# A change to a kernel

A Trainium2 kernel in Tile for eight cores. Each change is traced through the code before it is run; then its result is given, and at the end why.

## The inputs

From the reference program:

~~~python
D_MODEL = 1024
BATCH = 1
SEQ = 512
DEPTH = 2
HEAD_DIM = 64
DIFF_HEADS = 4
DIFF_VDIM = 2 * HEAD_DIM
SB_HEADS = 8
DIFF_WIDTH = DIFF_HEADS * DIFF_VDIM
SB_WIDTH = SB_HEADS * HEAD_DIM
MIX_WIDTH = DIFF_WIDTH + SB_WIDTH
DIFF_QK = DIFF_HEADS * 2 * HEAD_DIM
SB_QK = SB_HEADS * HEAD_DIM
IN_WIDTH = 2 * DIFF_QK + DIFF_WIDTH + 2 * SB_QK + SB_WIDTH
Q_BLOCK = 128
PEER_HEADS = 8
N_KEYS = 128
N_EXPERTS = N_KEYS * N_KEYS
PEER_TOPK = 16
HALF_Q = 128
QUERY_DIM = 2 * HALF_Q
TOKEN_CHUNK = 128
DEEPNORM_ALPHA = (2.0 * DEPTH) ** 0.25
DEEPNORM_BETA = (8.0 * DEPTH) ** -0.25
LN_EPS = 1e-5
RMS_EPS = 1e-5
kernel_name = "hymba_diff_stickbreak_peer_deepnorm"
_drawn_inputs = setup_float32
def setup_float32(seed: int = 0) -> dict:
    key = jax.random.key(0)
    ks = jax.random.split(key, 16)
    f32 = jnp.float32
    beta = DEEPNORM_BETA
    col_scale = np.concatenate([np.ones(2 * DIFF_QK), np.full(DIFF_WIDTH, beta),
                                np.ones(2 * SB_QK), np.full(SB_WIDTH, beta)]).astype(np.float32)
    x = jax.random.normal(ks[0], (BATCH, SEQ, D_MODEL), f32)
    w_in = jax.random.normal(ks[1], (DEPTH, D_MODEL, IN_WIDTH), f32) * (D_MODEL ** -0.5) * jnp.asarray(col_scale)
    lam_q1 = 0.1 * jax.random.normal(ks[2], (DEPTH, HEAD_DIM), f32)
    lam_k1 = 0.1 * jax.random.normal(ks[3], (DEPTH, HEAD_DIM), f32)
    lam_q2 = 0.1 * jax.random.normal(ks[4], (DEPTH, HEAD_DIM), f32)
    lam_k2 = 0.1 * jax.random.normal(ks[5], (DEPTH, HEAD_DIM), f32)
    subln_g = 1.0 + 0.02 * jax.random.normal(ks[6], (DEPTH, DIFF_VDIM), f32)
    w_o = jax.random.normal(ks[7], (DEPTH, MIX_WIDTH, D_MODEL), f32) * (MIX_WIDTH ** -0.5) * beta
    ln1_g = 1.0 + 0.02 * jax.random.normal(ks[8], (DEPTH, D_MODEL), f32)
    ln1_b = 0.02 * jax.random.normal(ks[9], (DEPTH, D_MODEL), f32)
    w_query = jax.random.normal(ks[10], (DEPTH, D_MODEL, PEER_HEADS * QUERY_DIM), f32) * (D_MODEL ** -0.5)
    sub_keys = jax.random.normal(ks[11], (DEPTH, PEER_HEADS, 2, N_KEYS, HALF_Q), f32) * (HALF_Q ** -0.5)
    expert_u = jax.random.normal(ks[12], (DEPTH, N_EXPERTS, D_MODEL), f32) * (D_MODEL ** -0.5) * beta
    expert_v = jax.random.normal(ks[13], (DEPTH, N_EXPERTS, D_MODEL), f32) * beta
    ln2_g = 1.0 + 0.02 * jax.random.normal(ks[14], (DEPTH, D_MODEL), f32)
    ln2_b = 0.02 * jax.random.normal(ks[15], (DEPTH, D_MODEL), f32)
    return {"x": x, "w_in": w_in, "lam_q1": lam_q1, "lam_k1": lam_k1, "lam_q2": lam_q2,
            "lam_k2": lam_k2, "subln_g": subln_g, "w_o": w_o, "ln1_g": ln1_g, "ln1_b": ln1_b,
            "w_query": w_query, "sub_keys": sub_keys, "expert_u": expert_u, "expert_v": expert_v,
            "ln2_g": ln2_g, "ln2_b": ln2_b}
def setup_float32(seed=0):
    import zlib
    import numpy as np
    out = dict(_drawn_inputs(seed))
    spreads = {}
    factors = {'lam_q2': 3.183, 'subln_g': 5.009}
    for name, (base, spread) in spreads.items():
        noise = np.random.default_rng([zlib.crc32(name.encode()), seed]).standard_normal(out[name].shape)
        drawn = base * np.exp(spread * noise) if base else spread * noise
        out[name] = __import__('jax').numpy.asarray(drawn.astype(out[name].dtype))
    for name, factor in factors.items():
        out[name] = (out[name] * factor).astype(out[name].dtype)
    return out
def setup_inputs():
    return {k: jnp.asarray(v).astype(jnp.bfloat16) for k, v in setup_float32(0).items()}
~~~

## The kernel

This version passes the check below.

~~~python
import math
import ml_dtypes
import numpy as np
import concourse.bass as bass
import concourse.tile as tile
from concourse import mybir
F32 = mybir.dt.float32
BF16 = mybir.dt.bfloat16
I32 = mybir.dt.int32
ALU = mybir.AluOpType
AF = mybir.ActivationFunctionType
AX = mybir.AxisListType
RG = [list(range(8))]
ALL8 = ("core_a", "core_b", "hbm")
DEPTH = 2
ALPHA = (2.0 * DEPTH) ** 0.25
EPS = 1e-5
NEG = -1.0e30
OFFS = 1.0 / 64.0
N2 = 14 * 5
NCAND = 32 + N2
def input_shard_spec():
    return {
        "w_query": (None, None, ALL8),
        "sub_keys": (None, ALL8, None, None, None),
        "expert_u": (None, ALL8, None),
        "expert_v": (None, ALL8, None),
    }
def _bf(a):
    return np.asarray(a, dtype=np.float32).astype(ml_dtypes.bfloat16)
def kernel(tc: tile.TileContext, ins: dict, outs: list) -> None:
    nc = tc.nc
    out = outs[0]
    x_d, w_in_d, w_o_d = ins["x"], ins["w_in"], ins["w_o"]
    wq_d, sk_d, u_d, v_d = ins["w_query"], ins["sub_keys"], ins["expert_u"], ins["expert_v"]
    r = np.arange(128)
    ident_np = np.eye(128)
    tri_np = np.where(r[:, None] >= r[None, :], -1.0, 0.0)
    m01_np = np.where(r[None, :] > r[:, None], 1.0, 0.0)
    negT_np = np.where(r[None, :] > r[:, None], 0.0, NEG)
    negD_np = np.where(r[None, :] <= r[:, None], 0.0, NEG)
    iota_np = np.broadcast_to(r[None, :], (128, 128))
    cbf = np.concatenate(
        [ident_np, tri_np, m01_np, negT_np, negD_np, iota_np,
         np.full((128, 128), -1.0), np.full((128, 128), 1.0 / 1024), np.full((128, 128), 1.0 / 128)], axis=1)
    cbf_t = nc.inline_tensor(_bf(cbf), name="cbf")
    slopes = [2.0 ** (-8.0 * (i + 1) / 4) for i in range(4)]
    t = np.arange(512)
    aug = np.zeros((4, 2, 4, 512), np.float32)
    for h in range(4):
        aug[h, 0] = np.stack([np.ones(512), t % 128, np.ones(512), t - t % 128])
        aug[h, 1] = np.stack([slopes[h] * (t % 128), -slopes[h] * np.ones(512),
                              slopes[h] * (t - t % 128), -slopes[h] * np.ones(512)])
    aug_t = nc.inline_tensor(_bf(aug), name="augt")
    iota7_t = nc.inline_tensor(np.broadcast_to((np.arange(512) % 128).astype(np.int32)[None], (128, 512)).copy(),
                               name="iota7")
    pid = nc.sync.partition_id()
    import contextlib
    es = contextlib.ExitStack()
    with es:
        cp = es.enter_context(tc.sbuf_pool(name="cp", bufs=1))
        big = es.enter_context(tc.sbuf_pool(name="big", bufs=1))
        wk = es.enter_context(tc.sbuf_pool(name="wk", bufs=1))
        wk3 = es.enter_context(tc.sbuf_pool(name="wk3", bufs=3))
        wk2 = es.enter_context(tc.sbuf_pool(name="wk2", bufs=2))
        pp = es.enter_context(tc.tile_pool(name="pp", bufs=8, space=bass.MemoryType.PSUM))
        def ps(shape, dt=F32, name="ps"):
            return pp.tile(shape, dt, tag="ps", name=name)
        ones_w = big.tile([128, 1024], BF16, tag="v5", name="ones_w")
        nc.vector.memset(ones_w[:, 0:512], 1.0)
        xt = big.tile([128, 4, 1024], BF16, tag="gs0", name="xload")
        cb = cp.tile([128, 9 * 128], BF16, name="cb")
        nc.scalar.dma_start(out=cb[:, 0:128], in_=cbf_t[:, 0:128])
        def load_x(q):
            nc.sync.dma_start(out=xt[:, q, :], in_=x_d[0, q * 128:(q + 1) * 128, :])
        load_x(0)
        load_x(1)
        nc.scalar.dma_start(out=cb[:, 128:1152], in_=cbf_t[:, 128:1152])
        nc.scalar.dma_start(out=xt[:, 2, :], in_=x_d[0, 256:384, :])
        ident, tri, m01, negT, negD, iota, negones, ones_d, ones_v = [cb[:, i * 128:(i + 1) * 128] for i in range(9)]
        def load_win(l, on=None):
            wqk = big.tile([128, 8, 2, 128], BF16, tag="wqk", name="wqk")
            wv = big.tile([128, 8, 192], BF16, tag="wv", name="wv")
            src = w_in_d[l].rearrange("(k p) n -> p k n", p=128)
            for j, (o0, o1) in enumerate(((1536, 2048), (0, 512))):
                d_ = nc.sync.dma_start(out=wqk[:, :, j, 0:64], in_=src[:, :, bass.ds(pid * 64 + o0, 64)])
                if on is not None:
                    gate(d_, on)
                nc.sync.dma_start(out=wqk[:, :, j, 64:128], in_=src[:, :, bass.ds(pid * 64 + o1, 64)])
            nc.sync.dma_start(out=wv[:, :, 0:128], in_=src[:, :, bass.ds((pid // 2) * 128 + 1024, 128)])
            nc.sync.dma_start(out=wv[:, :, 128:192], in_=src[:, :, bass.ds(pid * 64 + 2560, 64)])
            return wqk, wv
        def load_wo(l, on=None):
            wo = big.tile([128, 8, 1024], BF16, tag="wo", name="wo")
            yield wo
            for c in (4, 5, 6, 7, 0, 1, 2, 3):
                d_ = nc.sync.dma_start(out=wo[:, c, :], in_=w_o_d[l, c * 128:c * 128 + 128, :])
                if on is not None:
                    gate(d_, on)
                yield
        def load_wq(l, on=None):
            wq = big.tile([128, 8, 256], BF16, tag="wq", name="wq")
            d_ = nc.sync.dma_start(out=wq[:], in_=wq_d[l].rearrange("(k p) n -> p k n", p=128))
            if on is not None:
                gate(d_, on)
            sk = wk.tile([128, 2, 128], BF16, tag="sk", name="sk")
            d_ = nc.sync.dma_start(out=sk[:], in_=sk_d[l, 0].rearrange("p n c -> n p c"))
            if on is not None:
                gate(d_, on)
            return wq, sk
        def load_row(src, l, i, on=None):
            t_ = big.tile([128, 1024], BF16, tag="v%d" % i, name="v%d" % i)
            d_ = nc.sync.dma_start(out=t_[:], in_=src[l, i * 128:(i + 1) * 128, :])
            if on is not None:
                gate(d_, on)
            return t_
        def gate(ins_, on):
            tc.add_manual_dep(ins_.ins, on.ins.name, mybir.DependencyInfo(mybir.DependencyClass.Sync, mybir.DependencyReason.DATA),
                              reason="bulk load behind an exchange")
        qa = wk.tile([68, 512], BF16, name="qa")
        ka = wk.tile([68, 512], BF16, name="ka")
        nc.sync.dma_start(out=qa[64:68, :], in_=aug_t[bass.ds(pid // 2, 1), 0].rearrange("o a b -> (o a) b"))
        nc.sync.dma_start(out=ka[64:68, :], in_=aug_t[bass.ds(pid // 2, 1), 1].rearrange("o a b -> (o a) b"))
        win = load_win(0)
        lamv = wk.tile([128, 4, 2, 64], BF16, tag="ptT", name="lamv")
        for i, n in enumerate(("lam_q1", "lam_k1", "lam_q2", "lam_k2")):
            nc.sync.dma_start(out=lamv[:, i, :, :], in_=ins[n][:, :].unsqueeze(0).broadcast_to([128, 2, 64]))
            if i == 1:
                load_x(3)
        wq, sk = load_wq(0)
        wo_src = iter(load_wo(0))
        wo = next(wo_src)
        xown = big.tile([64, 1024], BF16, tag="gr0", name="xown")
        nc.sync.dma_start(out=xown[0:32, :], in_=x_d[0, bass.ds(pid * 32, 32), :])
        nc.sync.dma_start(out=xown[32:64, :], in_=x_d[0, bass.ds(pid * 32 + 256, 32), :])
        lnp = wk.tile([66, 128], BF16, name="lnp")
        for i, n in enumerate(("ln1_g", "ln1_b", "ln2_g", "ln2_b")):
            nc.sync.dma_start(out=lnp[16 * i:16 * i + 16, :], in_=ins[n][:, :].rearrange("l (k p) -> (l k) p", p=128))
            if i % 2:
                next(wo_src)
        next(wo_src)
        nc.sync.dma_start(out=lnp[64:66, :], in_=ins["subln_g"][:, :])
        for _ in wo_src:
            pass
        un = [load_row(u_d, 0, i) for i in range(1)]
        un_at = [22.5] * 1
        iota7 = cp.tile([128, 128], I32, name="iota7s")
        nc.sync.dma_start(out=iota7[:], in_=iota7_t[:, 0:128])
        epsb = cp.tile([128, 1], F32, name="epsb")
        nc.vector.memset(epsb[:], EPS)
        dm = cp.tile([1, 1], F32, name="dm")
        def preload(func, ap):
            nc.scalar.activation(dm[:], ap, func, scale=0.0, bias=epsb[0:1, :])
        lnT = cp.tile([128, 66], F32, name="lnT")
        neglam = cp.tile([128, 2], F32, name="neglam")
        subg = cp.tile([128, 2], F32, name="subg")
        def lam_params():
            lprod = wk.tile([128, 2, 2, 64], F32, tag="selF", name="lprod")
            nc.gpsimd.tensor_tensor(lprod[:], lamv[:, 0::2], lamv[:, 1::2], ALU.mult)
            lsum = wk.tile([128, 2, 2], F32, name="lsum")
            nc.vector.tensor_reduce(lsum[:], lprod[:], AX.X, ALU.add)
            lexp = wk.tile([128, 2, 2], F32, name="lexp")
            nc.scalar.activation(lexp[:], lsum[:], AF.Exp)
            nc.vector.tensor_tensor(neglam[:], lexp[:, 1, :], lexp[:, 0, :], ALU.subtract)
            for l in range(DEPTH):
                li = 0.8 - 0.6 * math.exp(-0.3 * l)
                nc.vector.tensor_scalar(neglam[:, l:l + 1], neglam[:, l:l + 1], -li, None, ALU.add)
        def ln_params():
            lnp_ps = ps([128, 66], BF16, "lnp_ps")
            nc.tensor.transpose(out=lnp_ps[:], in_=lnp[:], identity=ident[0:66, 0:66])
            nc.vector.tensor_copy(lnT[:], lnp_ps[:])
            for l in range(DEPTH):
                li = 0.8 - 0.6 * math.exp(-0.3 * l)
                nc.vector.tensor_scalar(subg[:, l:l + 1], lnT[:, 64 + l:65 + l], 1.0 - li, None, ALU.mult)
        def lnparam(which, l):
            return lnT[:, which * 16 + l * 8:which * 16 + l * 8 + 8]
        def exchange(dst, src, pattern, a2a, **sz):
            with tc.collective(replica_groups=RG, shared_outs=[dst], sems=1) as cc:
                (recv,) = cc.sems
                kw = {"rearrange" if a2a else "repeat": pattern, "sizes": sz or None}
                inc = cc.remote_dma_broadcast_einops(dst, src, remote_sem=recv, **kw)
                cc.wait_inc(recv, inc, acquire=[dst])
        def keep_warm(n):
            w = ps([128, 512], F32, "warm")
            for _ in range(n):
                nc.tensor.matmul(w[:], ones_w[:, 0:128], ones_w[:, 0:512], start=True, stop=True)
        chains, clock = [], [0.0]
        def spawn(gen, prio, wait=0.0):
            chains.append([prio, len(chains), clock[0] + wait, gen])
        def run():
            while chains:
                ready = [c for c in chains if c[2] <= clock[0] + 1e-9]
                if not ready:
                    clock[0] = min(c[2] for c in chains)
                    continue
                c = min(ready, key=lambda c: (c[0], c[1]))
                try:
                    dur, lat = next(c[3])
                    clock[0] += dur
                    c[2] = clock[0] + lat
                except StopIteration:
                    chains.remove(c)
        IR, H1, VP = [], [None], {0: [], 1: []}
        XM, XF, AV, UT, VT, WF, KEYQ, UQ, UN = {}, {}, {}, {}, {}, {}, {}, {}, {}
        WIN, WO, ON = {0: win}, {0: wo}, {"xt": None}
        done = {}
        h = cp.tile([128, 2, 8, 32], F32, name="h")
        soff = {0: [0, 256], 1: [384, 640, 896, 1152]}
        poff = [0, 128, 384, 768]
        def more_u(on, i0, i1):
            for i in range(i0, i1):
                un.append(load_row(u_d, 0, i, on))
                un_at.append(clock[0] + 0.8 * (i - i0) + (9.0 if i < 7 else 4.5))
        def new_xt(kind, a):
            return big.tile([128, 8, 8, 32], BF16, tag="X%s%d" % (kind, a), name="X%s%d" % (kind, a))
        def gather(dst, xo):
            exchange(dst[:].rearrange("p r k t -> p r (k t)"), xo[:].rearrange("p k t -> p (k t)"), "R p f -> S p R f", False)
        def norm(l, a, ap, gi, res, last=False):
            h1 = wk2.tile([128, 8, 32], F32, tag="h1", name="h1")
            hb = wk.tile([128, 8, 32], BF16, tag="hb", name="hb")
            H1[0] = nc.vector.scalar_tensor_tensor(h1[:].rearrange("p k t -> p (k t)"),
                                                   h[:, a].rearrange("p k t -> p (k t)"), ALPHA, ap, ALU.mult, ALU.add)
            nc.scalar.activation(hb[:], h1[:], AF.Copy)
            slow = l == 0 and a == 1
            yield 0.0, 2.2 if slow else 1.2
            mean = ps([128, 32], F32, "mean")
            for k in range(8):
                nc.tensor.matmul(mean[:], ones_d, hb[:, k, :], start=(k == 0), stop=(k == 7))
            c = wk.tile([128, 8, 32], F32, tag="c", name="c")
            sq = wk.tile([128, 8, 32], BF16, tag="sq", name="sq")
            nc.vector.tensor_tensor(c[:], h1[:], mean[:].unsqueeze(1).broadcast_to([128, 8, 32]), ALU.subtract)
            nc.scalar.activation(sq[:], c[:], AF.Square)
            yield 0.4, 2.8 if slow else 1.2
            var = ps([128, 32], F32, "var")
            for k in range(8):
                nc.tensor.matmul(var[:], ones_d, sq[:, k, :], start=(k == 0), stop=(k == 7))
            cg = wk.tile([128, 8, 32], F32, tag="cg", name="cg")
            nc.vector.tensor_tensor(cg[:], c[:], lnparam(gi, l).unsqueeze(2).broadcast_to([128, 8, 32]), ALU.mult)
            rstd = wk.tile([128, 32], F32, tag="rstd", name="rstd")
            nc.scalar.activation(rstd[:], var[:], AF.Abs_reciprocal_sqrt, bias=epsb[:])
            xo = wk2.tile([128, 8, 32], BF16, tag="xo", name="xo")
            bb = lnparam(gi + 1, l).unsqueeze(2).broadcast_to([128, 8, 32])
            nc.vector.tensor_tensor(cg[:], cg[:], rstd[:].unsqueeze(1).broadcast_to([128, 8, 32]), ALU.mult)
            nc.vector.tensor_tensor(xo[:], cg[:], bb, ALU.add)
            res.append((xo, cg, bb, rstd))
        def keep_residual(a, res):
            xo, cg, bb, rstd = res[0]
            nc.gpsimd.tensor_tensor(h[:, a], cg[:], bb, ALU.add)
        def front(l, a):
            X = XM[l, a]
            if a == 0:
                att = big.tile([128, 6912], BF16, tag="att", name="att")
                AV[l] = (att[:, 0:1280], att[:, 1280:2560], att[:, 2560:3072], att[:, 3072:3584],
                         att[:, 3584:4352].rearrange("p (q n) -> p q n", q=4), att[:, 4352:5632], att[:, 5632:6912])
            wqk, wv = WIN[l]
            sp, ww, qs, ks, vtok, P, PT = AV[l]
            cs = slice(256 * a, 256 * a + 256)
            for j, (dq_, dk_) in enumerate(((qs, ks), (qa, ka))):
                pq = ps([128, 256], F32, "pq")
                for k in range(8):
                    nc.tensor.matmul(pq[:], wqk[:, k, j, :], X[:, :, k, :], start=(k == 0), stop=(k == 7))
                if j == 0:
                    nc.vector.tensor_scalar(dq_[0:64, cs], pq[0:64, :], 0.125, None, ALU.mult)
                    nc.vector.tensor_copy(dk_[0:64, cs], pq[64:128, :])
                else:
                    nc.scalar.activation(dq_[0:64, cs], pq[0:64, :], AF.Copy, scale=0.125)
                    nc.scalar.activation(dk_[0:64, cs], pq[64:128, :], AF.Copy)
                yield 1.05, 0.0
            nk = 2 * a + 2
            so = soff[a]
            ns = [256] * (nk - 1) + [128]
            zb = [ps([128, 512], F32, "zb") for _ in range(a + 1)]
            z = [zb[kb // 2][:, 256 * (kb % 2):256 * (kb % 2) + ns[kb]] for kb in range(nk)]
            for kb in range(nk):
                nc.tensor.matmul(z[kb], ks[0:64, kb * 128:kb * 128 + 128], qs[0:64, 256 * a + 256 - ns[kb]:256 * a + 256],
                                 start=(kb % 2 == 0), stop=True, skip_group_check=True)
            if a == 0:
                sb_ = ps([128, 384], F32, "sb")
                s = {1: sb_[:, 0:256], 0: sb_[:, 256:384]}
            else:
                s = {3: ps([128, 512], F32, "s3")[:], 2: ps([128, 384], F32, "s2")[:]}
            for qb in (2 * a + 1, 2 * a):
                n = 128 * (qb + 1)
                nc.tensor.matmul(s[qb], qa[:, qb * 128:n], ka[:, 0:n], start=(qb != 0), stop=False, skip_group_check=True)
                nc.tensor.matmul(s[qb][:, qb * 128:n], ident, negD, start=False, stop=True, skip_group_check=True)
            for kb0 in range(0, nk, 2):
                n = ns[kb0] + ns[kb0 + 1]
                nc.scalar.activation(sp[:, so[kb0]:so[kb0] + n], zb[kb0 // 2][:, 0:n], AF.Softplus)
            for kb in (nk - 2, nk - 1):
                nc.vector.tensor_tensor(sp[:, so[kb]:so[kb] + 128], sp[:, so[kb]:so[kb] + 128], m01, ALU.mult)
            mx = wk2.tile([128, 2], F32, tag="mx", name="mx")
            zs = wk2.tile([128, 2], F32, tag="zs", name="zs")
            rz = wk2.tile([128, 2], F32, tag="rz", name="rz")
            dgt = wk.tile([128, 2, 128], BF16, tag="dg", name="dg")
            for qb in (2 * a + 1, 2 * a):
                n = 128 * (qb + 1)
                b = qb - 2 * a
                nc.vector.tensor_reduce(mx[:, b:b + 1], s[qb], AX.X, ALU.max, negate=True)
                nc.scalar.activation(P[:, poff[qb]:poff[qb] + n], s[qb], AF.Exp, bias=mx[:, b:b + 1],
                                     accum_out=zs[:, b:b + 1])
                nc.vector.reciprocal(rz[:, b:b + 1], zs[:, b:b + 1])
                nc.vector.tensor_scalar(dgt[:, b], ident, rz[:, b:b + 1], None, ALU.mult)
            yield 0.8, 0.0
            for q in (2 * a, 2 * a + 1):
                pv = ps([128, 192], F32, "pv")
                for k in range(8):
                    for u in range(4):
                        nc.tensor.matmul(pv[32 * u:32 * u + 32, :], X[:, 4 * (q % 2) + u, k, :], wv[:, k, :],
                                         start=(k == 0), stop=(k == 7), tile_position=(0, 32 * u))
                nc.any.tensor_copy(vtok[:, q, :], pv[:])
                yield 0.85, (1.1 if q % 2 else 0.0)
            for kb in range(nk - 1, -1, -1):
                n = ns[kb]
                nc.tensor.matmul(z[kb], tri, sp[:, so[kb]:so[kb] + n], start=False, stop=False, skip_group_check=True)
                for k2 in range(kb + 1, nk):
                    nc.tensor.matmul(z[kb][:, n - ns[k2]:n], negones, sp[:, so[k2]:so[k2] + ns[k2]], start=False,
                                     stop=False, skip_group_check=True)
                if kb >= 2 * a:
                    nc.tensor.matmul(z[kb][:, 0:128], ident, negT, start=False, stop=True, skip_group_check=True)
            yield (0.4 if a == 0 else 1.4), 3.2 if l == 1 and a == 0 else 2.4
            ops = ps([128, 256], F32, "ops")
            pts = []
            for qb in (2 * a + 1, 2 * a):
                n = 128 * (qb + 1)
                ptp = ps([128, n], F32, "ptp")
                for kb in range(qb + 1):
                    nc.tensor.matmul(ptp[:, kb * 128:kb * 128 + 128], P[:, poff[qb] + kb * 128:poff[qb] + kb * 128 + 128],
                                     dgt[:, qb - 2 * a], start=True, stop=True)
                pt = PT[:, poff[qb]:poff[qb] + n]
                nc.vector.tensor_copy(pt, ptp[:])
                pts.append((qb, pt))
            for kb0 in range(0, nk, 2):
                n = ns[kb0] + ns[kb0 + 1]
                nc.scalar.activation(ww[:, so[kb0]:so[kb0] + n], zb[kb0 // 2][:, 0:n], AF.Exp)
            if (l, a) != (0, 0):
                preload(AF.Abs_reciprocal_sqrt, ww[0:1, so[0]:so[0] + 1])
            yield (0.2 if a == 0 else 0.6), 0.6 if l == 0 and a == 0 else 1.2
            for qb, pt in pts:
                b = qb - 2 * a
                for kb in range(qb + 1):
                    nc.tensor.matmul(ops[:, b * 128:b * 128 + 128], vtok[:, kb, 0:128],
                                     pt[:, kb * 128:kb * 128 + 128], start=(kb == 0), stop=(kb == qb))
            snd = wk.tile([128, 8, 48], BF16, tag="snd", name="snd")
            rcv = wk.tile([128, 8, 48], BF16, tag="rcv%d" % a, name="rcv")
            nc.vector.tensor_copy(snd[:, :, 0:32], ops[:].rearrange("p (s t) -> p s t", s=8))
            sbp = ps([64, 256], F32, "sbp")
            for kb in range(nk):
                nc.tensor.matmul(sbp[:, 256 - ns[kb]:256], vtok[:, kb, 128:192], ww[:, so[kb]:so[kb] + ns[kb]],
                                 start=(kb == 0), stop=(kb == nk - 1))
            sbv = sbp[:].rearrange("p (s u t) -> p s u t", s=8, u=2)
            for u in range(2):
                (nc.scalar.copy if u else nc.vector.tensor_copy)(snd[64 * u:64 * u + 64, :, 32:48], sbv[:, :, u])
            exchange(rcv[:], snd[:], "R p S f -> S p R f", True)
            rdd = rcv[:, :, 0:32]
            dd = wk.tile([128, 4, 32], F32, tag="dd", name="dd")
            dd_i = nc.vector.scalar_tensor_tensor(dd[:], rdd[:, 1::2, :], neglam[:, l:l + 1], rdd[:, 0::2, :],
                                                  ALU.mult, ALU.add)
            dq = wk.tile([128, 128], BF16, tag="dq", name="dq")
            nc.vector.tensor_tensor(dq[:].rearrange("p (h t) -> p h t", h=4), dd[:], dd[:], ALU.mult)
            mts = wk.tile([128, 4, 32], BF16, tag="mts", name="mts")
            mtd = wk.tile([128, 4, 32], BF16, tag="mtd", name="mtd")
            for u in range(2):
                for j in range(2):
                    m_i = nc.vector.tensor_copy(mts[64 * j:64 * j + 64, :, 16 * u:16 * u + 16],
                                                rcv[64 * u:64 * u + 64, j::2, 32:48])
            if l == 0:
                more_u(m_i, 1 + 4 * a, 5 + 2 * a)
            yield 0.9, 4.6
            ms = ps([128, 128], F32, "ms")
            nc.tensor.matmul(ms[:], ones_v, dq[:], start=True, stop=True)
            rs = wk.tile([128, 128], F32, tag="rs", name="rs")
            nc.scalar.activation(rs[:], ms[:], AF.Abs_reciprocal_sqrt, bias=epsb[:])
            nc.vector.scalar_tensor_tensor(mtd[:].rearrange("p h t -> p (h t)"),
                                           dd[:].rearrange("p h t -> p (h t)"), subg[:, l:l + 1], rs[:],
                                           ALU.mult, ALU.mult)
            yield 0.1, 1.9
            mix = ps([128, 8, 32], F32, "mix")
            for c0, mt in ((4, mts), (0, mtd)):
                for k in range(8):
                    for c_ in range(4):
                        nc.tensor.matmul(mix[:, k], WO[l][:, c0 + c_, k * 128:k * 128 + 128], mt[:, c_, :],
                                         start=(c0 == 4 and c_ == 0 and k == 0), stop=(c0 == 0 and c_ == 3),
                                         skip_group_check=True)
                if c0 == 4:
                    yield 1.8, 0.0
            res = []
            yield 1.8, 0.0
            yield from norm(l, a, mix[:].rearrange("p k t -> p (k t)"), 0, res)
            XF[l, a] = new_xt("f", a)
            gather(XF[l, a], res[0][0])
            preload(AF.Gelu, res[0][3][0:1, 0:1])
            keep_residual(a, res)
            yield 0.4, 6.6 if l == 0 and a == 1 else 4.6
            while KEYQ[l]:
                KEYQ[l].pop(0)()
            rt_ = routing(XF[l, a], WF[l])
            s_i = next(rt_)
            if l == 0:
                more_u(s_i, 7 + 4 * a, 11 + 5 * a)
            elif a == 0:
                for i in range(6, 16):
                    UN[i] = load_row(u_d, 1, i, s_i)
            spawn(up(l, a), 3)
            last = (l, a) == (1, 1)
            yield 2.1, 0.6 if last else 0.8
            for sel in rt_:
                yield 0.0, (3.8 if last else 4.3) if sel is not None else (1.2 if last else 1.7)
            selF = send_sel(sel)
            yield 0.3, (6.6, 5.0)[l] if a else 5.4
            GS = big.tile([128, 8, 16, 32], BF16, tag="gs%d" % a, name="GS")
            GR = big.tile([128, 8, 16, 32], BF16, tag="gr%d" % a, name="GR")
            CH = 4
            iotaR = IR[0]
            for c_ in range(32 // CH):
                A = wk3.tile([128, 128, CH], BF16, tag="A", name="A")
                Bm = wk3.tile([128, 128, CH], BF16, tag="Bm", name="Bm")
                ts_ = slice(c_ * CH, c_ * CH + CH)
                def col(v):
                    return selF[:, v, ts_].unsqueeze(1).broadcast_to([128, 128, CH])
                nc.vector.tensor_tensor(A[:], iotaR[:], col(0), ALU.is_equal)
                nc.vector.tensor_tensor(Bm[:], iotaR[:], col(1), ALU.is_equal)
                nc.vector.tensor_tensor(A[:], A[:], col(2), ALU.mult)
                gp = ps([128, 4, 128], F32, "gp")
                for t_ in range(CH):
                    nc.tensor.matmul(gp[:, t_], Bm[:, :, t_], A[:, :, t_], start=True, stop=True)
                nc.scalar.copy(GS[:, :, :, c_ * CH:c_ * CH + CH].rearrange("p s i t -> p (s i) t"),
                               gp[:].rearrange("p t n -> p n t"))
                if c_ % 2:
                    yield 0.6, 2.2
            exchange(GR[:].rearrange("p r i t -> p r (i t)"), GS[:].rearrange("p s i t -> p s (i t)"),
                     "R p S f -> S p R f", True)
            done["g", l, a] = (GR, clock[0] + 5.0)
            start_down(l, a)
        HH = {}
        def up(l, a):
            for i in range(16):
                cost = 1.05
                if VP[l] and VP[l][0] <= i and (a or i > 1):
                    j_ = VP[l].pop(0)
                    VT[l][j_] = load_row(v_d, l, j_, g_i)
                while UQ[l] and len(UQ[l]) > 13 - i:
                    if not UQ[l][0].ready():
                        if i in UT[l]:
                            break
                        yield 0.0, 1.0
                        continue
                    UQ[l].pop(0)()
                    cost += 0.6
                if (l, i) not in HH:
                    HH[l, i] = big.tile([128, 2, 8, 32], BF16, tag="hh%d" % i, name="hh%d" % i)
                up_ = ps([128, 256], F32, "up")
                for k in range(8):
                    nc.tensor.matmul(up_[:], UT[l][i][:, k, :], XF[l, a][:, :, k, :], start=(k == 0), stop=(k == 7))
                g_i = nc.scalar.activation(HH[l, i][:, a].rearrange("p r t -> p (r t)"), up_[:], AF.Gelu)
                if l == 0 and a == 1:
                    if i == 9:
                        WIN[1] = load_win(1, g_i)
                    if i == 12:
                        wq1, sk1 = load_wq(1, g_i)
                        WF[1], KEYQ[1] = make_keys(wq1, sk1)
                        spawn(filler(KEYQ[1], 1.0), 2.5, 12.0)
                    if i == 0:
                        WO[1] = big.tile([128, 8, 1024], BF16, tag="wo", name="wo")
                    if i < 8:
                        gate(nc.sync.dma_start(out=WO[1][:, i, :], in_=w_o_d[1, i * 128:i * 128 + 128, :]), g_i)
                yield cost, 0.0
            while VP[l]:
                j_ = VP[l].pop(0)
                VT[l][j_] = load_row(v_d, l, j_)
            done["u", l, a] = True
            start_down(l, a)
        def start_down(l, a):
            if ("g", l, a) in done and ("u", l, a) in done:
                GR, at = done["g", l, a]
                for i in range(16):
                    nc.vector.tensor_tensor(HH[l, i][:, a], HH[l, i][:, a], GR[:, :, i, :], ALU.mult)
                spawn(down(l, a), 2, max(0.0, at - clock[0]))
        def down(l, a):
            final = l == 0 and a == 1
            split = l == 1 and a == 1
            nh = 2 if split else 1
            YS = [big.tile([128, 8, 8 // nh, 32], BF16, tag="gs%d" % (a - j), name="YS") for j in range(nh)]
            YR = [big.tile([128, 8, 8 // nh, 32], BF16, tag="gr%d" % (a - j), name="YR") for j in range(nh)]
            acc = [None]
            def part(j):
                if acc[0] is None:
                    acc[0] = ps([128, 256], F32, "ysum")
                w = 256 // nh
                for r_ in range(8):
                    nc.tensor.matmul(acc[0][:, w * j:w * j + w], ident, YR[j][:, r_].rearrange("p k t -> p (k t)"),
                                     start=(r_ == 0 and j == 0), stop=(r_ == 7), skip_group_check=True)
                return acc[0]
            def send(j):
                exchange(YR[j][:].rearrange("p r k t -> p r (k t)"), YS[j][:].rearrange("p s k t -> p s (k t)"),
                         "R p S f -> S p R f", True)
            for kh in range(2):
                if split and kh == 1:
                    yv = [ps([128, 256], F32, "yp")[:] for _ in range(4)]
                else:
                    yps = [ps([128, 2, 256], F32, "yp") for _ in range(2)]
                    yv = [yps[k // 2][:, k % 2] for k in range(4)]
                own = split and kh == 1
                def mm(i, k):
                    kk = 4 * kh + k
                    nc.tensor.matmul(yv[k], VT[l][i][:, kk * 128:kk * 128 + 128],
                                     HH[l, i][:, a].rearrange("p r t -> p (r t)"),
                                     start=(i == 0 and (k % 2 == 0 or own)), stop=(i == 15), skip_group_check=True)
                def evac(k2):
                    kk = (4 * kh if nh == 1 else 0) + 2 * k2
                    Y = YS[kh if split else 0]
                    if own:
                        for u in range(2):
                            (nc.vector.tensor_copy if u else nc.scalar.copy)(
                                Y[:, :, kk + u, :], yv[2 * k2 + u].rearrange("p (s t) -> p s t", s=8))
                        return
                    (nc.vector.tensor_copy if k2 else nc.scalar.copy)(
                        Y[:, :, kk:kk + 2, :].rearrange("p s k t -> p k s t"),
                        yps[k2][:].rearrange("p k (s t) -> p k s t", s=8))
                def freed(i):
                    if final and kh == 1 and i < 6:
                        UN[i] = load_row(u_d, 1, i)
                for i in range(12):
                    for k in range(4):
                        mm(i, k)
                    freed(i)
                    if split and kh == 1 and i == 10:
                        part(0)
                    yield 0.53, 0.0
                for k2 in range(2):
                    if own:
                        for k in (2 * k2, 2 * k2 + 1):
                            for i in range(12, 16):
                                mm(i, k)
                    else:
                        for i in range(12, 16):
                            mm(i, 2 * k2)
                            mm(i, 2 * k2 + 1)
                            if k2:
                                freed(i)
                    evac(k2)
                    yield 1.05, 0.0
                if split and kh == 0:
                    preload(AF.Abs_reciprocal_sqrt, HH[l, 15][0:1, a, 0, 0:1])
                if split or kh == 1:
                    send(kh if split else 0)
            if final:
                UT[1], VT[1], UQ[1] = make_u(UN, 1)
                spawn(filler(UQ[1]), 4, 1.0)
            spawn(tail(l, a, part, nh - 1), 0, 4.0)
        def tail(l, a, part, j):
            ys_ = part(j)
            res = []
            for n, st in enumerate(norm(l, a, ys_[:], 2, res)):
                yield (st[0] + 1.1, st[1]) if n == 0 else st
            xo = res[0][0]
            if l + 1 < DEPTH:
                XM[l + 1, a] = new_xt("m", a)
                gather(XM[l + 1, a], xo)
                keep_residual(a, res)
                spawn(front(l + 1, a), 0, 0.4 + (6.6 if a else 4.6))
                return
            yield 0.4, 1.3
            ot = big.tile([32, 1024], BF16, tag="ut%d" % a, name="ot")
            orr = [big.tile([32, 8, 512], BF16, tag=("wo", "att")[j], name="orr") for j in range(2)]
            for j in range(2):
                op = ps([32, 4, 128], BF16, "op")
                for k in range(4):
                    nc.tensor.transpose(out=op[:, k], in_=xo[:, 4 * j + k, :], identity=ident)
                (nc.scalar.copy if j else nc.vector.tensor_copy)(ot[:, 512 * j:512 * j + 512],
                                                                 op[:].rearrange("p k n -> p (k n)"))
            with tc.collective(replica_groups=RG, shared_outs=[o_[:] for o_ in orr], sems=2) as cc:
                inc = [cc.remote_dma_broadcast_einops(orr[j][:], ot[:, 512 * j:512 * j + 512], remote_sem=cc.sems[j],
                                                      repeat="R p f -> S p R f") for j in range(2)]
                for j in range(2):
                    cc.wait_inc(cc.sems[j], inc[j], acquire=[orr[j][:]])
            for j in range(2):
                nc.sync.dma_start(out=out[0, a * 256:a * 256 + 256, 512 * j:512 * j + 512].rearrange("(r p) d -> p r d", p=32),
                                  in_=orr[j][:])
        def filler(q, lat=0.0):
            while q:
                if hasattr(q[0], "ready") and not q[0].ready():
                    yield 0.0, 1.0
                    continue
                q.pop(0)()
                yield 0.6, lat
        def make_keys(wq, sk):
            q = []
            skT = wk.tile([128, 2, 128], BF16, tag="skT", name="skT")
            wqT = wk.tile([128, 2, 1024], BF16, tag="wqT", name="wqT")
            wf = wk.tile([128, 8, 256], BF16, tag="wf", name="wf")
            def f_sk():
                skp = ps([128, 2, 128], BF16, "skp")
                for p in range(2):
                    nc.tensor.transpose(out=skp[:, p], in_=sk[:, p, :], identity=ident)
                nc.vector.tensor_copy(skT[:], skp[:])
            def f_wq(p):
                wp = ps([128, 8, 128], BF16, "wp")
                for k in range(8):
                    nc.tensor.transpose(out=wp[:, k], in_=wq[:, k, p * 128:p * 128 + 128], identity=ident)
                nc.vector.tensor_copy(wqT[:, p, :], wp[:].rearrange("p k n -> p (k n)"))
            def f_wf(k2):
                fp = ps([128, 2, 2, 128], F32, "fp")
                for a in range(2):
                    for p in range(2):
                        k = 2 * k2 + a
                        nc.tensor.matmul(fp[:, a, p], wqT[:, p, k * 128:k * 128 + 128], skT[:, p, :],
                                         start=True, stop=True)
                nc.vector.tensor_copy(wf[:, 2 * k2:2 * k2 + 2, :].rearrange("p a n -> p (a n)"),
                                   fp[:].rearrange("p a b n -> p (a b n)"))
            q.append(f_sk)
            q.extend((lambda p=p: f_wq(p)) for p in range(2))
            q.extend((lambda k2=k2: f_wf(k2)) for k2 in range(4))
            return wf, q
        def make_u(un, l):
            ut, vt, q = {}, {}, []
            def f(i):
                tp = ps([128, 8, 128], BF16, "utp")
                for k in range(8):
                    nc.tensor.transpose(out=tp[:, k], in_=un[i][:, k * 128:k * 128 + 128], identity=ident)
                u = big.tile([128, 8, 128], BF16, tag="ut%d" % i, name="ut%d" % i)
                nc.any.tensor_copy(u[:], tp[:])
                ut[i] = u
                VP[l].append(i)
            class Unit:
                def __init__(self, i):
                    self.i = i
                def ready(self):
                    return self.i in un if isinstance(un, dict) else self.i < len(un) and clock[0] >= un_at[self.i]
                def __call__(self):
                    f(self.i)
            q.extend(Unit(i) for i in range(16))
            return ut, vt, q
        def routing(XT, wf):
            rt = wk.tile([128, 512 + 6 * NCAND], I32, tag="wqT", name="rt")
            S = rt[:, 0:512].rearrange("p (q a n) -> p q a n", q=2, a=2)
            sp_ = ps([128, 2, 256], F32, "scp")
            for q in range(2):
                for k in range(8):
                    for u in range(4):
                        nc.tensor.matmul(sp_[32 * u:32 * u + 32, q], XT[:, 4 * q + u, k, :], wf[:, k, :],
                                         start=(k == 0), stop=(k == 7), tile_position=(0, 32 * u))
            s_i = nc.vector.scalar_tensor_tensor(
                S.rearrange("p q a n -> p (q a) n"), sp_[:].rearrange("p q (b n) -> p (q b) n", b=2).bitcast(I32), ~127,
                iota7[:].unsqueeze(1).broadcast_to([128, 4, 128]), ALU.bitwise_and, ALU.bitwise_or)
            yield s_i
            T = wk.tile([128, 2, 2, 16], I32, tag="T", name="T")
            Sf, Tf = S.bitcast(F32), T[:].bitcast(F32)
            for q in range(2):
                for p in range(2):
                    nc.vector.max(out=Tf[:, q, p, 0:8], in_=Sf[:, q, p, :])
                    nc.vector.match_replace(out=Sf[:, q, p, :], in_to_replace=Tf[:, q, p, 0:8], in_values=Sf[:, q, p, :],
                                            imm_value=-3.0e38)
                    nc.vector.max(out=Tf[:, q, p, 8:16], in_=Sf[:, q, p, :])
                yield None
            D = wk.tile([128, 2, 2, 16], F32, tag="D", name="D")
            nc.vector.tensor_tensor(D[:], Tf, Tf[:, :, :, 0:1].broadcast_to([128, 2, 2, 16]), ALU.subtract)
            nc.vector.tensor_scalar(D[:, :, 0, :], D[:, :, 0, :], -OFFS, None, ALU.add)
            I0 = wk.tile([128, 2, 16], I32, tag="I0", name="I0")
            I1 = wk.tile([128, 2, 16], I32, tag="I1", name="I1")
            nc.vector.tensor_scalar(I0[:], T[:, :, 0, :], 127, 7, ALU.bitwise_and, ALU.logical_shift_left)
            nc.vector.tensor_scalar(I1[:], T[:, :, 1, :], 127, None, ALU.bitwise_and)
            C, CI, Cp = [rt[:, 512 + i * 2 * NCAND:512 + (i + 1) * 2 * NCAND].rearrange("p (q n) -> p q n", q=2) for i in range(3)]
            C = C.bitcast(F32)
            for q in range(2):
                for (o, a0, na, nb) in ((0, 0, 2, 16), (32, 2, 14, 5)):
                    nc.vector.tensor_tensor(
                        C[:, q, o:o + na * nb].rearrange("p (a b) -> p a b", a=na),
                        D[:, q, 0, a0:a0 + na].unsqueeze(2).broadcast_to([128, na, nb]),
                        D[:, q, 1, 0:nb].unsqueeze(1).broadcast_to([128, na, nb]), ALU.add)
                    nc.gpsimd.tensor_tensor(
                        CI[:, q, o:o + na * nb].rearrange("p (a b) -> p a b", a=na),
                        I0[:, q, a0:a0 + na].unsqueeze(2).broadcast_to([128, na, nb]),
                        I1[:, q, 0:nb].unsqueeze(1).broadcast_to([128, na, nb]), ALU.add)
            nc.vector.scalar_tensor_tensor(Cp.rearrange("p q n -> p (q n)"),
                                           C.rearrange("p q n -> p (q n)").bitcast(I32), ~16383,
                                           CI.rearrange("p q n -> p (q n)"), ALU.bitwise_and, ALU.bitwise_or)
            B = wk.tile([128, 2, 16], I32, tag="B", name="B")
            Cf, Bf = Cp.bitcast(F32), B[:].bitcast(F32)
            for q in range(2):
                nc.vector.max(out=Bf[:, q, 0:8], in_=Cf[:, q, :])
                nc.vector.match_replace(out=Cf[:, q, :], in_to_replace=Bf[:, q, 0:8], in_values=Cf[:, q, :],
                                        imm_value=-3.0e38)
                nc.vector.max(out=Bf[:, q, 8:16], in_=Cf[:, q, :])
            E = wk.tile([128, 2, 16], F32, tag="E", name="E")
            nc.scalar.activation(E[:], Bf, AF.Exp)
            es_ = wk.tile([128, 2], F32, tag="es", name="es")
            nc.vector.tensor_reduce(es_[:], E[:], AX.X, ALU.add)
            nc.vector.reciprocal(es_[:], es_[:])
            sel = wk.tile([128, 2, 3, 16], BF16, tag="sel", name="sel")
            nc.vector.tensor_tensor(sel[:, :, 2, :], E[:], es_[:].unsqueeze(2).broadcast_to([128, 2, 16]), ALU.mult)
            ij = wk.tile([128, 2, 2, 16], I32, tag="ij", name="ij")
            nc.vector.tensor_scalar(ij[:, 0], B[:], 7, 127, ALU.logical_shift_right, ALU.bitwise_and)
            nc.vector.tensor_scalar(ij[:, 1], B[:], 127, None, ALU.bitwise_and)
            nc.vector.tensor_copy(sel[:, :, 0:2, :].rearrange("p q v k -> p v q k"), ij[:])
            yield sel
        def send_sel(sel):
            selp = ps([48, 256], BF16, "selp")
            for q in range(2):
                nc.tensor.transpose(out=selp[:, q * 128:q * 128 + 128],
                                    in_=sel[:, q].rearrange("p v k -> p (v k)"), identity=ident)
            selT = wk.tile([48, 256], BF16, tag="selT", name="selT")
            nc.vector.tensor_copy(selT[:], selp[:])
            selR = wk2.tile([128, 3, 32], BF16, tag="selR", name="selR")
            exchange(selR[:], selT[:], "R (v k) (S t) -> S (R k) v t", True, v=3, k=16, t=32)
            return selR
        def residual0():
            hp = ps([128, 8, 64], BF16, "hp")
            for k in range(8):
                nc.tensor.transpose(out=hp[:, k], in_=xown[:, k * 128:(k + 1) * 128], identity=ident[0:64, 0:64])
            nc.vector.tensor_copy(h[:].rearrange("p a k t -> p k a t"), hp[:].rearrange("p k (a t) -> p k a t", a=2))
            yield 0.5, 0.0
        def params():
            lam_params()
            yield 0.0, 7.0
            ln_params()
            IR.append(wk.tile([128, 128, 4], BF16, tag="ptT", name="iotaR"))
            nc.gpsimd.tensor_copy(IR[0][:], iota.unsqueeze(2).broadcast_to([128, 128, 4]))
            yield 0.2, 0.0
        with tc.manual_schedule(engines={mybir.EngineType.PE}):
            UT[0], VT[0], UQ[0] = make_u(un, 0)
            def x_tile(q):
                if q % 2 == 0:
                    XM[0, q // 2] = new_xt("m", q // 2)
                tp = ps([128, 8, 4, 32], BF16, "xtp")
                for k in range(8):
                    nc.tensor.transpose(out=tp[:, k].rearrange("p r t -> p (r t)"), in_=xt[:, q, k * 128:(k + 1) * 128],
                                        identity=ident)
                (nc.vector.tensor_copy if q else nc.scalar.copy)(
                    XM[0, q // 2][:, 4 * (q % 2):4 * (q % 2) + 4].rearrange("p r k t -> p k r t"), tp[:])
            def x_tiles():
                for q in (2, 3):
                    x_tile(q)
                    yield 0.6, 0.0
            keep_warm(6)
            x_tile(0)
            x_tile(1)
            keep_warm(7)
            preload(AF.Softplus, epsb[0:1, :])
            clock[0] = 6.2
            spawn(front(0, 0), 0)
            spawn(x_tiles(), 0, 4.0)
            WF[0], KEYQ[0] = make_keys(wq, sk)
            spawn(filler(KEYQ[0], 1.5), 4, 7.7)
            spawn(front(0, 1), 0, 8.2)
            spawn(params(), 1, 7.4)
            spawn(residual0(), 1, 12.0)
            def first_units():
                while len(UQ[0]) > 8:
                    if not UQ[0][0].ready():
                        yield 0.0, 1.0
                        continue
                    UQ[0].pop(0)()
                    yield 0.6, 0.0
            spawn(first_units(), 5, 13.0)
            run()
~~~

## The check

Each version is built for the chip and then run in the instruction-level simulator with its race detector on. The run must end, and the outputs must be finite and agree with the reference within bounds. A version can fail by a data race, a semaphore race, a deadlock, NaN or inf, wrong values, a read of memory that it has not written, or a refusal by the build. The simulator fills memory that was never written with NaN and refuses most reads of bytes that still belong to an earlier tile. Tile gives a tile its slot at its first write; tiles of one tag take their slots in the order in which the code first writes them, while other ready work may be reordered; a deadlock over slots is found when the kernel is built.

## Change 1, to the kernel above

~~~diff
--- before.py
+++ after.py
@@ -94,10 +94,11 @@
             wo = big.tile([128, 8, 1024], BF16, tag="wo", name="wo")
             yield wo
             for c in (4, 5, 6, 7, 0, 1, 2, 3):
+                on = yield
                 d_ = nc.sync.dma_start(out=wo[:, c, :], in_=w_o_d[l, c * 128:c * 128 + 128, :])
                 if on is not None:
                     gate(d_, on)
-                yield
+            yield
         def load_wq(l, on=None):
             wq = big.tile([128, 8, 256], BF16, tag="wq", name="wq")
             d_ = nc.sync.dma_start(out=wq[:], in_=wq_d[l].rearrange("(k p) n -> p k n", p=128))
@@ -130,6 +131,7 @@
         wq, sk = load_wq(0)
         wo_src = iter(load_wo(0))
         wo = next(wo_src)
+        next(wo_src)
         xown = big.tile([64, 1024], BF16, tag="gr0", name="xown")
         nc.sync.dma_start(out=xown[0:32, :], in_=x_d[0, bass.ds(pid * 32, 32), :])
         nc.sync.dma_start(out=xown[32:64, :], in_=x_d[0, bass.ds(pid * 32 + 256, 32), :])
@@ -140,10 +142,8 @@
                 next(wo_src)
         next(wo_src)
         nc.sync.dma_start(out=lnp[64:66, :], in_=ins["subln_g"][:, :])
-        for _ in wo_src:
-            pass
-        un = [load_row(u_d, 0, i) for i in range(1)]
-        un_at = [22.5] * 1
+        next(wo_src)
+        un, un_at = [], []
         iota7 = cp.tile([128, 128], I32, name="iota7s")
         nc.sync.dma_start(out=iota7[:], in_=iota7_t[:, 0:128])
         epsb = cp.tile([128, 1], F32, name="epsb")
@@ -308,7 +308,7 @@
                         nc.tensor.matmul(pv[32 * u:32 * u + 32, :], X[:, 4 * (q % 2) + u, k, :], wv[:, k, :],
                                          start=(k == 0), stop=(k == 7), tile_position=(0, 32 * u))
                 nc.any.tensor_copy(vtok[:, q, :], pv[:])
-                yield 0.85, (1.1 if q % 2 else 0.0)
+                yield 0.85, ((0.3 if l == 0 and a == 0 else 1.1) if q % 2 else 0.0)
             for kb in range(nk - 1, -1, -1):
                 n = ns[kb]
                 nc.tensor.matmul(z[kb], tri, sp[:, so[kb]:so[kb] + n], start=False, stop=False, skip_group_check=True)
@@ -317,7 +317,7 @@
                                      stop=False, skip_group_check=True)
                 if kb >= 2 * a:
                     nc.tensor.matmul(z[kb][:, 0:128], ident, negT, start=False, stop=True, skip_group_check=True)
-            yield (0.4 if a == 0 else 1.4), 3.2 if l == 1 and a == 0 else 2.4
+            yield (0.4 if a == 0 else 1.4), (1.6, 3.2)[l] if a == 0 else 2.4
             ops = ps([128, 256], F32, "ops")
             pts = []
             for qb in (2 * a + 1, 2 * a):
@@ -342,7 +342,7 @@
                                      pt[:, kb * 128:kb * 128 + 128], start=(kb == 0), stop=(kb == qb))
             snd = wk.tile([128, 8, 48], BF16, tag="snd", name="snd")
             rcv = wk.tile([128, 8, 48], BF16, tag="rcv%d" % a, name="rcv")
-            nc.vector.tensor_copy(snd[:, :, 0:32], ops[:].rearrange("p (s t) -> p s t", s=8))
+            s_c = nc.vector.tensor_copy(snd[:, :, 0:32], ops[:].rearrange("p (s t) -> p s t", s=8))
             sbp = ps([64, 256], F32, "sbp")
             for kb in range(nk):
                 nc.tensor.matmul(sbp[:, 256 - ns[kb]:256], vtok[:, kb, 128:192], ww[:, so[kb]:so[kb] + ns[kb]],
@@ -351,6 +351,10 @@
             for u in range(2):
                 (nc.scalar.copy if u else nc.vector.tensor_copy)(snd[64 * u:64 * u + 64, :, 32:48], sbv[:, :, u])
             exchange(rcv[:], snd[:], "R p S f -> S p R f", True)
+            if l == 0 and a == 0:
+                for _ in range(4):
+                    wo_src.send(s_c)
+                more_u(s_c, 0, 1)
             rdd = rcv[:, :, 0:32]
             dd = wk.tile([128, 4, 32], F32, tag="dd", name="dd")
             dd_i = nc.vector.scalar_tensor_tensor(dd[:], rdd[:, 1::2, :], neglam[:, l:l + 1], rdd[:, 0::2, :],
@@ -738,7 +742,7 @@
             preload(AF.Softplus, epsb[0:1, :])
             clock[0] = 6.2
             spawn(front(0, 0), 0)
-            spawn(x_tiles(), 0, 4.0)
+            spawn(x_tiles(), 0, 6.1)
             WF[0], KEYQ[0] = make_keys(wq, sk)
             spawn(filler(KEYQ[0], 1.5), 4, 7.7)
             spawn(front(0, 1), 0, 8.2)
~~~

### Trace

1. The diff, hunk by hunk.
 - `load_wo`: each trip now stops at `on = yield` before its DMA, and a final `yield` follows the loop. Touches tile `wo`.
 - An extra `next(wo_src)` follows `wo = next(wo_src)`.
 - The drain loop becomes one `next(wo_src)`; `un, un_at = [], []`, so row `v0` is not loaded there.
 - The latency after the second `pv` becomes 0.3 for (0,0), from 1.1.
 - The latency after the `tri` matmuls becomes 1.6 for (0,0), from 2.4.
 - `s_c` names the copy into `snd`.
 - After the exchange of (0,0): four `wo_src.send(s_c)` and `more_u(s_c, 0, 1)`.
 - `x_tiles` wait: 6.1, from 4.0.

2. Does the generator load all eight chunks without a StopIteration? The first `next` yields `wo`, and the added one stops before c=4. In the `lnp` loop, i=1 loads c=4 and i=3 loads c=5. The next call loads 6 and the last loads 7, stopping before c=0. The four sends load c=0, 1, 2, 3, and the fourth ends on the trailing `yield`. `iter` of a generator is that generator, so `send` exists. All eight chunks are traced before `mix` of (0,0).

3. Can the gate form a cycle? `gate(d_, on)` makes each DMA wait for `s_c`, a VectorE copy traced before the exchange. `s_c` depends on `ops`, which reads `vtok` and `pt`; neither needs `wo` chunks 0 to 3 nor `un`. No cycle.

4. Are the `un` indices still aligned? `more_u(s_c,0,1)` appends index 0, then `more_u(m_i, 1, 5)` appends 1 to 4, and a=1 appends 5 and 6. `Unit.ready` tests `self.i < len(un)`, so an early poll merely yields. Tag `v0` now gets its first write here, still ahead of the `v_d` row of that tag, because `f(0)` must pop first.

5. The timings are not only estimates: `run()` uses them to choose the order in which Python emits instructions, and a read emitted before its write has no producer. So the clock has to be worked through. Entries at 6.2, as (priority, index, ready time): front(0,0) (0,0,6.2); x_tiles (0,1,12.3); filler (4,2,13.9); front(0,1) (0,3,14.4); params (1,4,13.6); residual0 (1,5,18.2); first_units (5,6,19.2).

6. front(0,0) runs alone at first: `pq` twice to 7.25 and 8.30, scores to 9.10, `pv` to 9.95 and 10.80, ready again at 11.10. The `tri` chunk runs 11.10 to 11.50, ready at 13.10. x_tiles starts at 12.3: q=2 to 12.9, q=3 to 13.5.

7. Does front(0,1) meet `XM[0,1]` unset, now that x_tiles is later? `XM[0, q // 2] = new_xt(...)` runs at 12.3 and the second half is written by 13.5, while front(0,1) cannot start before 14.4. This closes.

8. At 13.5, front(0,0) runs the `ptp` chunk to 13.7, ready at 14.3. x_tiles ends. params then runs its first part, `lam_params()`, and `yield 0.0, 7.0` makes it ready at 20.7. The filler runs 13.9 to 14.5. At 14.5, front(0,0) has the lowest index and runs the `ops`, exchange and `dd` chunk to 15.4; `yield 0.9, 4.6` makes it ready at 20.0. `neglam`, read by `dd`, was written at 13.7, so that read is covered.

9. front(0,1) takes 15.4 to 20.0: 1.05, 1.05, 0.8, 0.85, 0.85, then sleeps until 21.1. Nothing of priority 1 gets in, since it is always ready with priority 0. At 20.0 front(0,0) is ready and resumes with the `ms` chunk.

10. What does that chunk read? `nc.vector.scalar_tensor_tensor(mtd..., dd..., subg[:, l:l + 1], rs[:], ...)`. Who writes `subg`? Only `ln_params()`: `nc.vector.tensor_scalar(subg[:, l:l + 1], lnT[:, 64 + l:65 + l], 1.0 - li, ...)`. It is called only in `params()` after the 7.0 wait, ready at 20.7. At 20.0 it has not been emitted. Should rounding put 20.0 a hair short, residual0 would go first to 20.5, or the clock would step to front's own time; params at 20.7 is still behind.

11. Was this order safe before the change? front(0,0) then slept to 11.9 after `pv`, ran `tri` 12.0 to 12.4 and slept to 14.8. The filler and then front(0,1) pushed its `ptp` chunk to 15.55 and its exchange chunk to 16.8, ending 17.7, so `ms` was ready at 22.3. params' first part ran at 13.6 and its second was ready at 20.6; with both fronts asleep after 20.2, `ln_params` was emitted at 20.7, ahead of 22.3. The shortened latencies move `ms` from 22.3 to 20.0 and leave the `7.0` in place, which reverses the two.

12. Does anything else fill `subg`? It is a `cp` tile with no memset. Emitted in this order, the later write becomes a write after the read, so Tile's dependency tracking would hold the write back rather than the read.

13. PSUM under the new order: between chunks at most `zb` (one for a=0, two for a=1), and later `mix`, stay held, while `xtp`, `skp` and `pv` free on their copies. Well under eight.

14. Ranking: the generator, the gates, `un` and `XM` all close. The read of `subg[:, 0:1]` with no earlier write is fixed by the emission order and does not depend on engine timing. The expected failure is a read of memory never written, met at the first `mtd` of layer 0, a=0; if it were not refused there, NaN would spread from it.

Verdict before the run: it reads memory that it has not written, or goes out of bounds (chance of passing: 4 in 100).

### Result

The version read memory that it had not written, or went out of bounds.

~~~text
concourse.bass_interp.WorkerFailure: Worker process crashed during simulation: 1 (exit code 1), 2 (exit code 1), 3 (exit code 1), 4 (exit code 1), 6 (exit code 1), 7 (exit code 1)
Worker 1 raised RuntimeError: Attempt to read data for sbuf tensor subg_166 (id: 24) accessed memory that's uninitialized
(The other workers' errors are in this exception's `raised`, and on stderr.)
~~~

## Trying a fix

Step 10 of the trace found it: `ms` of `front(0, 0)` resumes at 20.0 and reads `subg[:, l:l + 1]`, while `ln_params()` waits until 20.7. That is `subg_166` in worker 1's message. The repair needs an earlier time and a priority above `front(0, 1)`, which fills 15.4 to 20.0.

~~~diff
--- before.py
+++ after.py
@@ -716,5 +716,5 @@
         def params():
             lam_params()
-            yield 0.0, 7.0
+            yield 0.0, 4.0
             ln_params()
             IR.append(wk.tile([128, 128, 4], BF16, tag="ptT", name="iotaR"))
@@ -747,5 +747,5 @@
             spawn(filler(KEYQ[0], 1.5), 4, 7.7)
             spawn(front(0, 1), 0, 8.2)
-            spawn(params(), 1, 7.4)
+            spawn(params(), -1, 7.4)
             spawn(residual0(), 1, 12.0)
             def first_units():
~~~

`lam_params()` stays at 13.7; `params` is ready at 17.7 and, ranked first, emits `ln_params()` at 18.3, before `ms`, now at 20.2. `residual0` follows at 20.3, before `norm` reads `h`. The `lnp_ps` slot needs only one copy to free it, and the `lnp` loads precede the gated ones. The remaining risk is a later order in layer 1 that the first crash hid, or one among slots that the patch itself makes; estimates there leave room. Chance of passing: 85 in 100.

The patched version passed the check.

The pass confirms that `ln_params()` emitted before `ms` removes the read; the patched version was not run on a chip. The patch cures the fault and keeps the whole change. It gives up the place of `params()` behind both fronts, so the `lnp` transpose, which came after the `pv` chunks of `front(0, 1)` in the kernel before the change, now comes before them. "The repair needs an earlier time and a priority above" is false: by recount (not run), a wait of 0.0 at priority 1 emits `ln_params()` at 13.7.

## Why change 1 failed

`run()` picks the chain to resume by its clock, and Tile takes the dependence from the order in which the code emits the instructions. Before the change, the latencies 1.1 and 2.4 kept the reader behind its writer. By recount (not run), putting back both would also restore the order, either one alone would not. A chip would be harmed too (not run): Tile would hold the later write behind the read, which would take whatever bytes the tile holds.

The trace in hindsight. Step 10 decided it, on the schedule of steps 6 to 9, set against the old schedule of step 11; these steps hold. The list of step 13 is too short: `down` also keeps its `yp` banks across yields, and `ysum` in the split case, which has no bearing on this fault. The first result settles step 10 and, as an error met in the simulator, shows that the build found no deadlock; beyond that it says little of the gates, the `un` rows or the banks. The patched version keeps all of these and passed, so the run showed no fault in them together; none was tested alone. The rounding doubt of step 10 is harmless, as `run()` allows `1e-9`. No step rested on left-out lines.

To carry over. When a change alters durations, latencies, waits or priorities in a clock that decides the order in which instructions are emitted, replay the clock for all chains, since a chain that shares no tile can still move the others, and check that each write is still emitted before the reads that need it.
